# A change to a kernel

A Trainium2 kernel in Tile. Each change is traced through the code before it is run; then its result is given, and at the end why.

## The inputs

From the reference program:

~~~python
D_MODEL = 1024
BATCH = 1
SEQ = 512
DEPTH = 1
EPS = 1e-6
A_GROUPS = 8
A_GROUP_DIM = D_MODEL // A_GROUPS
A_WIDTH = A_GROUPS * A_GROUP_DIM
CHUNK = 128
B_HEADS = 8
B_HEAD_DIM = D_MODEL // 16
B_V_DIM = 2 * B_HEAD_DIM
QK_WIDTH = B_HEADS * 2 * B_HEAD_DIM
B_WIDTH = B_HEADS * B_V_DIM
Q_BLOCK = 128
IN_COLS = 2 * A_WIDTH + 2 * QK_WIDTH + B_WIDTH
N_GROUPS = 4
EXPERTS_PER_GROUP = 8
N_EXPERTS = N_GROUPS * EXPERTS_PER_GROUP
TOP_K = 2
D_EXPERT = D_MODEL // 4
MOE_BLOCK = 128
CHUNK_2 = 64
SB_BLOCK = 128
DN_HEADS = 4
DN_DK = 128
DN_DV = 128
DN_CONV = 4
SB_HEADS = 8
SB_DH = 64
DN_WIDTH = DN_HEADS * DN_DV
SB_WIDTH = SB_HEADS * SB_DH
N_BRANCH = 2
A_QKV1 = 2 * DN_HEADS * DN_DK + DN_WIDTH
A_Z1 = A_QKV1 + DN_WIDTH
A_B1 = A_Z1 + DN_HEADS
A_A1 = A_B1 + DN_HEADS
B_QKV1 = A_A1 + 3 * SB_WIDTH
B_Z1 = B_QKV1 + SB_WIDTH
G1 = B_Z1 + N_BRANCH * D_MODEL
PROJ_WIDTH = G1
_drawn_inputs = setup_inputs
def setup_inputs(seed=0):
    out = dict(first_inputs(seed))
    for name, value in second_inputs(seed + 1).items():
        if name != "x":
            out[name + "_2"] = value
    return out
def setup_inputs(seed=0):
    import zlib
    import numpy as np
    out = dict(_drawn_inputs(seed))
    spreads = {}
    factors = {'v_norm_g': 3.841,
     'b_s': 3.051,
     'q_norm_g': 4.395,
     'k_norm_g': 2.943,
     'lambda_k1': 5.281,
     'lambda_q2': 5.657,
     'sub_norm_g': 4.047,
     'b_gate': 3.865,
     'b_rg': 6.009,
     'b_re': 4.889,
     'norm_gain_2': 5.877,
     'b_gate_2': 8.0,
     'dn_out_gain_2': 8.0,
     'sb_q_gain_2': 8.0,
     'sb_k_gain_2': 8.0}
    for name, (base, spread) in spreads.items():
        noise = np.random.default_rng([zlib.crc32(name.encode()), seed]).standard_normal(out[name].shape)
        drawn = base * np.exp(spread * noise) if base else spread * noise
        out[name] = __import__('jax').numpy.asarray(drawn.astype(out[name].dtype))
    for name, factor in factors.items():
        out[name] = (out[name] * factor).astype(out[name].dtype)
    return out
~~~

## The kernel

This version passes the check below. Parts that the changes do not touch are left out, as marked.

~~~python
import math
from contextlib import ExitStack, contextmanager, nullcontext
import concourse.bass as bass
import concourse.tile as tile
from concourse import mybir
from concourse._compat import with_exitstack
from concourse.masks import make_identity
F = mybir.dt.float32
R = mybir.dt.float32r
I32 = mybir.dt.int32
BF = mybir.dt.bfloat16
AF = mybir.ActivationFunctionType
OP = mybir.AluOpType
AX = mybir.AxisListType
PSUM = bass.MemoryType.PSUM
P = 128
# ... lines 17 to 23 left out
    K.tc.cur_priority = value
    yield
    K.tc.cur_priority = old
def rsqrt_newton(K, out, src, scale, n, tag):
    eng = K.nc.vector
# ... lines 29 to 31 left out
    eng.tensor_scalar(v, src, scale, EPS, op0=OP.mult, op1=OP.add)
    ti = t.bitcast(I32)
    eng.tensor_scalar(ti, v.bitcast(I32), 1, None, op0=OP.logical_shift_right)
    eng.tensor_scalar(y.bitcast(I32), ti, -1.0, float(0x5F3759DF), op0=OP.mult, op1=OP.add)
    for it in range(3):
        eng.scalar_tensor_tensor(t, y, -0.5, y, op0=OP.mult, op1=OP.mult)
        eng.tensor_mul(t, t, v)
        last = eng.scalar_tensor_tensor(out if it == 2 else y, t, 1.5, y, op0=OP.add, op1=OP.mult)
# ... lines 40 to 54 stand in the diff
    return parts
def dense(K, xs, W, n0, nk, evac, name, stationary="x", width=512, hook=None):
    nc = K.nc
    raws = load_w(K, W, n0, width, nk, name, hook)
    acc = [K.psd.tile([P, 512], F, name=f"acc_{name}_{t}", tag="acc") for t in range(4)]
    for k in range(0, nk, 2):
        wH = K.wp.tile([P, 2, width], R, name=f"wH_{name}_{k}", tag="wH", bufs=K.nwh)
        wL = K.wp.tile([P, 2, width], R, name=f"wL_{name}_{k}", tag="wL", bufs=K.nwh)
        split_plain(K, wH, wL, raws[k // 4][:, k % 4:k % 4 + 2], nc.gpsimd if k // 2 in K.pool_split else None)
        for kk in range(2):
            d = k + kk
            H, L = xs(d)
            for t in range(4):
                ts = slice(t * P, t * P + P)
                s, e = d == 0, d == nk - 1
                if stationary == "x":
                    nc.tensor.matmul(acc[t][:, :width], H[:, ts], wH[:, kk], start=s, stop=False)
                    nc.tensor.matmul(acc[t][:, :width], H[:, ts], wL[:, kk], start=False, stop=False)
# ... lines 73 to 79 left out
def transpose_x(K, x, rcol, gcol, hs, name):
    nc = K.nc
    src = [K.t8.tile([P, 4, 512], F, name=f"xn_{name}{n}", tag="t8") for n in range(2)]
# ... lines 83 to 85 left out
    for d in range(8):
        ps = K.psb.tile([P, 512], F, name=f"psT_{name}_{d}", tag="b", bufs=3)
        for t in range(4):
            nc.tensor.transpose(ps[:, t * P:t * P + P], src[d // 4][:, t, (d % 4) * P:(d % 4) * P + P], K.ident)
        H, L = hs(d)
        split_scaled(K, H, L, ps, gcol[:, d:d + 1])
def row_rms(K, src, out, name, both=False):
    nc = K.nc
    ss = K.sm.tile([P, 4, 2], F, name=f"ss_{name}", tag="ss")
    for t in range(4):
        for half in range(2):
            junk = K.sp.tile([P, 512], F, name=f"junk_{name}_{half}_{t}", tag=("junk", "jo")[half if both else 0],
                             bufs=(2, 1)[half if both else 0])
            if both and half:
                nc.vector.tensor_tensor_reduce(out=junk, in0=src[half][:, t], in1=src[half][:, t], op0=OP.mult, op1=OP.add,
                                               scale=1.0, scalar=0.0, accum_out=ss[:, t, half:half + 1])
# ... lines 102 to 116 left out
        K.c_off[key] = (cols, off)
        off += n
    ps = K.psb.tile([P, P], F, name=f"ps_cc{name}", tag="b", bufs=3)
    nc.tensor.transpose(ps, rows, K.ident)
    nc.vector.tensor_copy(cols, ps)
def consts_early(K, I):
    K.ident = K.cp.tile([P, P], F, name="ident")
    make_identity(K.nc, K.ident)
    K.c_off = {}
# ... lines 126 to 128 left out
    K.cc = colf
# ... lines 130 to 142 left out
def alibi(K):
    nc = K.nc
    base_i = K.sp.tile([P, 512], I32, name="base_i", tag="junk", bufs=2)
    nc.gpsimd.iota(base_i, [[1, 512]], base=-384, channel_multiplier=-1)
    base = K.cp.tile([P, 512], F, name="alibi")
# ... lines 148 to 151 left out
def neg_lambda(K, I):
    nc = K.nc
    lamv = K.sp.tile([P, 4, 64], F, name="lamv", tag="junk", bufs=2)
    for j, nm in enumerate(("lambda_q1", "lambda_k1", "lambda_q2", "lambda_k2")):
        nc.sync.dma_start(lamv[:, j], I[nm].to_broadcast((P, 64)))
    lp = K.sm.tile([P, 2, 64], F, name="lamp")
    nc.vector.tensor_mul(lp, lamv[:, 0::2], lamv[:, 1::2])
# ... lines 159 to 164 stand in the diff
def first_attention(K, I, hs, filler):
    nc = K.nc
    w_in = I["w_in"][0]
    base = K.alibi
    def load_half(hh):
        tok = {}
        ssq = {}
        for nm, n0 in (("q", 2048), ("k", 3072)):
            T = K.t8.tile([P, 4, 512], F, name=f"{nm}tok{hh}", tag="t8")
            ss = K.sm.tile([P, 4, 8], F, name=f"ss{nm}{hh}")
            def ev(t, acc, T=T, ss=ss, nm=nm):
                nc.scalar.copy(T[:, t], acc)
                junk = K.sp.tile([P, 512], F, name=f"jk{nm}{hh}{t}", tag="junk", bufs=2)
                nc.scalar.activation(junk, acc, AF.Square)
                nc.vector.tensor_reduce(ss[:, t], junk.rearrange("p (g d) -> p g d", d=64), axis=AX.X, op=OP.add)
            K.pool_split = (0, 1) if (nm, hh) == ("q", 0) else ()
            dense(K, hs, w_in, n0 + 512 * hh, 8, ev, f"{nm}{hh}")
# ... lines 182 to 190 left out
        V = K.t8.tile([P, 4, 512], F, name=f"vtok{hh}", tag="t8")
# ... lines 192 to 198 left out
    def scores(hh, j, Q, Kt):
        h = 4 * hh + j
        cs = slice(j * P, j * P + P)
        qk = K.t8r.tile([P, 4, 512], R, name=f"qkT{h}", tag="t8r")
        for i, (src, g) in enumerate(((Q, "gq"), (Kt, "gk"))):
# ... lines 204 to 213 left out
        for b in range(4):
# ... lines 215 to 217 left out
            for i, (u, w) in enumerate(((0, 2), (0, 3), (1, 2))):
                for c in range(2):
                    rs = slice(64 * c, 64 * c + 64)
# ... lines 221 to 235 left out
    def mix(st, V, O):
        h, cs, s, rec, coef, offs = st
        pso = K.psb.tile([P, 4, P], F, name=f"pso{h}", tag="ob", bufs=1)
        for b in range(4):
# ... lines 240 to 245 left out
            aT = K.sp.tile([P, 4, P], F, name=f"aT{h}_{b}", tag="aT", bufs=2)
# ... lines 247 to 253 left out
    def finish(hh, O):
        ss = K.sm.tile([P, 4, 4], F, name=f"sso{hh}")
        for t in range(4):
            junk = K.sp.tile([P, 512], F, name=f"jo{hh}{t}", tag="jo", bufs=1)
            nc.scalar.activation(junk, O[:, t], AF.Square)
            nc.vector.tensor_reduce(ss[:, t], junk.rearrange("p (g d) -> p g d", d=P), axis=AX.X, op=OP.add)
        r = K.sm.tile([P, 16], F, name=f"ro{hh}")
        rsqrt_newton(K, r, ss.rearrange("p a b -> p (a b)"), 1.0 / P, 16, f"o{hh}")
        for t in range(4):
            v = O[:, t].rearrange("p (g d) -> p g d", d=P)
            nc.vector.tensor_mul(v, v, r[:, 4 * t:4 * t + 4].unsqueeze(2).to_broadcast((P, 4, P)))
    def yb_half(hh, O):
        H = K.t8.tile([P, 4, 512], R, name=f"ybH{hh}", tag="t8")
        L = K.t8.tile([P, 4, 512], R, name=f"ybL{hh}", tag="t8")
# ... lines 268 to 275 left out
    for hh in range(2):
# ... lines 277 to 279 left out
        if True:
            O = K.t8.tile([P, 4, 512], F, name=f"otok{hh}", tag="t8")
# ... lines 282 to 289 left out
        K.tc.cur_priority = p0 + 20000
# ... lines 291 to 296 left out
        V = K.t8.tile([P, 4, 512], F, name=f"va{n}", tag="t8")
# ... lines 298 to 300 left out
            junk = K.sp.tile([P, 512], F, name=f"jva{n}{t}", tag="junk", bufs=2)
# ... lines 302 to 318 left out
        ps = K.psb.tile([P, 4, P], F, name=f"pswsT{q}", tag="b", bufs=3)
# ... lines 320 to 335 left out
        H = K.t8.tile([P, 4, 512], R, name=f"yaH{n}", tag="t8")
        L = K.t8.tile([P, 4, 512], R, name=f"yaL{n}", tag="t8")
# ... lines 338 to 364 left out
        H = K.t8.tile([P, 4, 512], R, name=f"mH_{bkey}{n}", tag="t8")
        L = K.t8.tile([P, 4, 512], R, name=f"mL_{bkey}{n}", tag="t8")
# ... lines 367 to 372 left out
def first_block(K, I, dbg):
# ... lines 374 to 377 left out
        t = K.t8.tile([P, 4, 512], F, name=f"x{half}", tag="t8")
# ... lines 379 to 382 left out
    K.alibi = alibi(K)
# ... lines 384 to 386 left out
    for half in range(2):
        h.append((K.t8.tile([P, 4, 512], R, name=f"hH{half}", tag="t8"),
                  K.t8.tile([P, 4, 512], R, name=f"hL{half}", tag="t8")))
# ... lines 390 to 404 left out
def out_and_logits(K, I, m, xr):
    nc = K.nc
    wr = K.cp.tile([P, 8, 36], F, name="wr")
    K.br = K.cp.tile([P, 36], F, name="br")
# ... lines 409 to 414 left out
    gg = K.t8r.tile([P, 2, 1024], F, name="g2b", tag="t8r")
    K.g2b = gg[:, 0]
    nc.scalar.dma_start(K.g2b, I["norm2_g"].to_broadcast((P, 1024)))
    G2 = K.t8r.tile([P, 2, 1024], F, name="G2", tag="t8r")
    K.Gs = [G2[:, 0], G2[:, 1], gg[:, 1]]
    for G in K.Gs:
        nc.gpsimd.memset(G, 0.0)
    K.h2d = K.dp.tile([512, 1024], F, name="x1d")
    K.ss2 = K.sm.tile([P, 4, 2], F, name="ss_n2")
    K.pre = {}
    def prefetch(e):
        K.pre[e] = moe_weights(K, I, e)
    x1, K.lgh = [], []
    for n in range(2):
        xo = K.t8.tile([P, 4, 512], F, name=f"x1_{n}", tag="t8")
# ... lines 430 to 447 left out
        for t in range(4):
            junk = K.sp.tile([P, 512], F, name=f"jn2{n}{t}", tag="jo", bufs=1)
            nc.scalar.activation(junk, xo[:, t], AF.Square, accum_out=K.ss2[:, t, n:n + 1])
# ... lines 451 to 457 left out
        psl = [K.psd.tile([P, 512], F, name=f"pslog{n}{t}", tag="acc") for t in range(4)]
        for d in range(4):
            for t in range(4):
                nc.tensor.matmul(psl[t][:, :36], xT[:, d, t * P:t * P + P], wr[:, 4 * n + d], start=(d == 0), stop=(d == 3))
        for t in range(4):
            if n:
                with K.tc.issue_after(rdone.ins):
                    nc.vector.tensor_add(lgh[:, t], K.lgh[:, t], psl[t][:, :36])
# ... lines 466 to 472 stand in the diff
    nc, V = K.nc, K.nc.vector
    it = K.sp.tile([P, 2, P], I32, name="it", tag="junk", bufs=2)
    nc.gpsimd.iota(it[:, 0], [[1, P]], base=0, channel_multiplier=0)
    nc.gpsimd.iota(it[:, 1, 0:1], [[0, 1]], base=0, channel_multiplier=1)
    nc.gpsimd.iota(it[:, 1, 1:9], [[1, 8]], base=-8, channel_multiplier=0)
    K.slot = K.cp.tile([P, P], F, name="slot")
    V.tensor_copy(K.slot, it[:, 0])
    K.pj = K.cp.tile([P, 9], F, name="pj")
    V.tensor_copy(K.pj, it[:, 1, 0:9])
    pf = K.pj[:, 0:1]
# ... lines 483 to 489 stand in the diff
    K.ustr = K.cp.tile([P, 2, P], BF, name="ustr")
    V.tensor_sub(K.ustr[:, 0], K.uinc, K.ident)
    V.tensor_copy(K.ustr[:, 1], K.ones)
    K.JJ = K.cp.tile([P, 64], F, name="JJ")
    V.tensor_add(K.JJ, K.ident[:, 0:64], K.ident[:, 64:128])
def router(K):
# ... lines 496 to 499 left out
    def tmp(*shape):
        nonlocal off
        n = 1
        for v in shape:
            n *= v
        a = scr[:, off:off + n]
        off += n
        if len(shape) == 2:
            a = a.rearrange("p (a b) -> p a b", b=shape[1])
        elif len(shape) == 3:
            a = a.rearrange("p (a b c) -> p a b c", b=shape[1], c=shape[2])
        return a
    V = nc.vector
    def bc(a, shape):
        return a.to_broadcast((P,) + shape)
# ... lines 515 to 520 left out
        V.tensor_reduce(mx, src, axis=AX.X, op=OP.max)
        V.tensor_tensor(oh, src, bc(mx.unsqueeze(3), (4, g, n)), op=OP.is_equal)
        V.tensor_mul(oh, oh, bc(jf[:, :n].unsqueeze(1).unsqueeze(1), (4, g, n)))
        V.tensor_reduce(fi, oh, axis=AX.X, op=OP.min)
        V.tensor_tensor(oh, oh, bc(fi.unsqueeze(3), (4, g, n)), op=OP.is_equal)
# ... lines 526 to 531 left out
    V.scalar_tensor_tensor(le2, oh1, NEG, le, op0=OP.mult, op1=OP.add)
# ... lines 533 to 535 left out
    E1, E2 = oh1, oh2
    V.tensor_mul(E1, E1, bc(og.unsqueeze(3), (4, 4, 8)))
    V.tensor_mul(E2, E2, bc(og.unsqueeze(3), (4, 4, 8)))
    M = K.sm.tile([P, 5, 32], BF, name="Mcount")
    Mv = M[:, 0:4].rearrange("p t e -> p (t e)")
    E1f, E2f = (a.rearrange("p t g e -> p (t g e)") for a in (E1, E2))
    V.tensor_add(Mv, E1f, E2f)
    pre = K.sm.tile([P, 5, 32], BF, name="precount")
    V.memset(pre[:, 0], 0.0)
    for t in range(4):
        V.tensor_add(pre[:, t + 1], pre[:, t], M[:, t])
    psp = K.psb.tile([P, 5, 32], F, name="pspos", tag="b", bufs=3)
    nc.tensor.matmul(psp[:, 0:4], K.ustr[:, 0], M[:, 0:4], start=True, stop=False)
    nc.tensor.matmul(psp[:, 0:4], K.ustr[:, 1], pre[:, 0:4], start=False, stop=True)
    nc.tensor.matmul(psp[:, 4], K.ustr[:, 1], pre[:, 4], start=True, stop=True)
    K.posm = K.cp.tile([P, 4, 32], F, name="posm")
# ... lines 552 to 581 stand in the diff
    K.mxi = K.cp.tile([P, 1], I32, name="mxi")
    V.tensor_copy(K.mxi, mxc)
    eg = tmp(4, 4)
    with K.tc.issue_after(done):
        V.tensor_sub(eg, lg[:, :, 0:4], bc(gm, (4, 4)))
    nc.scalar.activation(eg, eg, AF.Exp)
    gate = tmp(4)
    V.tensor_reduce(gate, eg, axis=AX.X, op=OP.add)
    V.reciprocal(gate, gate)
    d12, e2 = tmp(4, 4), tmp(4)
    with K.tc.issue_after(done):
        V.tensor_sub(d12, m2, m1)
    V.tensor_mul(d12, d12, og)
    V.tensor_reduce(e2, d12, axis=AX.X, op=OP.add)
    nc.scalar.activation(e2, e2, AF.Exp)
# ... lines 597 to 617 stand in the diff
        def src(w):
            return I[w][0][bass.ds(e, 1)].rearrange("o a b -> (o a) b")
        nm = "d"
    else:
        def src(w):
            return I[w][0][e]
        nm = str(e)
    w13 = []
    for q in range(2):
        t = K.t8.tile([P, 4, 512], F, name=f"w13_{nm}_{q}", tag="t8")
        for j, w in enumerate(("w1", "w3")):
            nc.sync.dma_start(t[:, :, 256 * j:256 * j + 256],
                              src(w)[512 * q:512 * q + 512, :].rearrange("(p c) n -> p c n", p=P))
        w13.append(t)
    if dyn or e % 3 == 2:
        w2 = K.wp.tile([P, 2, 1024], F, name=f"w2_{nm}", tag="raw", bufs=K.nraw)
    else:
        w2 = K.t8.tile([P, 2, 1024], F, name=f"w2_{nm}", tag="t8")
    nc.sync.dma_start(w2, src("w2").rearrange("(c p) n -> p c n", p=P))
    return w13, w2
def gather_rows(K, G, idx):
# ... lines 639 to 652 stand in the diff
        for d in range(4):
            nc.tensor.transpose(ps[:, d].rearrange("p a b -> p (a b)"), G[:, 512 * q + d:512 * q + 512:4], K.ident)
        H, L = S[:, 4 * q:4 * q + 4, :, 0], S[:, 4 * q:4 * q + 4, :, 1]
# ... lines 656 to 668 stand in the diff
                st = S[:, d, j].rearrange("p a b -> p (a b)")
                nc.tensor.matmul(a, st, wH[:, kk], start=(d == 0), stop=False)
                mm = nc.tensor.matmul(a, st, wL[:, kk], start=False, stop=(d == 7))
        K.last_in = mm
        if mid is not None and k == 2:
            with K.tc.issue_after(spl.ins), K.tc.issue_after(mm.ins):
                mid()
# ... lines 676 to 682 stand in the diff
        th = K.sp.tile([P, 2, 64], F, name=f"th{nm}{j}", tag="th", bufs=2)
        nc.scalar.activation(th, pm[:, 0:2], AF.Tanh, scale=0.5)
        hid = K.sp.tile([P, 2, 64], F, name=f"hid{nm}{j}", tag="hid", bufs=2)
        nc.vector.scalar_tensor_tensor(th, th, 1.0, pm[:, 0:2], op0=OP.add, op1=OP.mult)
        nc.vector.scalar_tensor_tensor(hid, th, 0.5, pm[:, 2:4], op0=OP.mult, op1=OP.mult)
        out.append(hid)
    return out
def expert_out(K, po, j, hid, w2):
    for n in range(2):
# ... lines 692 to 796 stand in the diff
    K.ones = c.tile([P, P], F, name="ones")
    nc.gpsimd.memset(K.ones, 1.0)
    K.uinc = c.tile([P, P], F, name="uinc")
    nc.gpsimd.affine_select(out=K.uinc, in_=K.ones, pattern=[[1, P]], base=0, channel_multiplier=-1,
                            compare_op=OP.is_ge, fill=0.0)
    up = K.sp.tile([P, P], F, name="upper", tag="junk", bufs=2)
    nc.vector.tensor_sub(up, K.uinc, K.ident)
    K.negm = c.tile([P, 2, P], BF, name="negm")
    nc.vector.tensor_copy(K.negm[:, 0], K.ident)
    nc.vector.tensor_scalar(K.negm[:, 1], up, -NEG, NEG, op0=OP.mult, op1=OP.add)
    xi = K.sp.tile([P, 2, P], I32, name="xi", tag="jo", bufs=1)
# ... lines 808 to 812 left out
    lm = [K.sp.tile([P, 4, P], F, name=f"lm{i}", tag="aT", bufs=2) for i in range(2)]
# ... lines 814 to 818 left out
    K.mask0 = c.tile([P, 2, P], F, name="mask0")
    K.maskl = c.tile([P, 4, P // 2], F, name="maskl")
    nc.vector.tensor_copy(K.mask0[:, 0], lm[0])
    for l0, n in ((0, 4), (4, 1)):
        ps = K.psb.tile([P, n, P], F, name=f"ps_lm{l0}", tag="b", bufs=3)
# ... lines 824 to 832 left out
    K.ntri = c.tile([P, 2, P], R, name="ntri")
# ... lines 834 to 839 left out
def delta_inputs(K, I, hs, W):
# ... lines 841 to 843 left out
    for ti, nm in enumerate(("k", "q", "v")):
# ... lines 845 to 847 left out
        T = K.t8.tile([P, 4, 512], F, name=f"tok2{nm}", tag="t8")
        def ev(h, acc, nm=nm, U=U, T=T, col0=col0, ti=ti):
# ... lines 850 to 855 left out
                nc.vector.scalar_tensor_tensor(y, U[:, h, j:j + 512], K.cc("cw", 12 * j + j0), y, op0=OP.mult, op1=OP.add)
            nc.scalar.activation(th, y, AF.Tanh, scale=0.5)
            nc.vector.scalar_tensor_tensor(y, th, 1.0, y, op0=OP.add, op1=OP.mult)
            ps = K.psb.tile([P, 4, P], F, name=f"psc{nm}{h}", tag="b", bufs=3)
            for t in range(4):
                nc.tensor.transpose(ps[:, t], y[:, t * P:t * P + P], K.ident)
            dst = T[:, :, h * P:h * P + P]
            if nm == "v":
                nc.scalar.activation(dst, ps, AF.Copy, scale=0.5)
            else:
                nc.scalar.copy(dst, ps)
                nc.scalar.activation(th.rearrange("p (t d) -> p t d", d=P), ps, AF.Square)
                nc.vector.tensor_reduce(ss[:, ti, :, h], th.rearrange("p (t d) -> p t d", d=P), axis=AX.X, op=OP.add)
        K.pool_split = (0, 1) if nm == "k" else (1, 3)
        dense(K, hs, W, col0, 8, ev, f"a{nm}", stationary="w")
        tok[nm] = T
    r = K.sm.tile([P, 2, 16], F, name="rqk")
    rsqrt_newton(K, r.rearrange("p a b -> p (a b)"), ss.rearrange("p a t h -> p (a t h)"), 0.25, 32, "qk2")
    nc.vector.tensor_scalar_mul(r[:, 0], r[:, 0], 0.5)
    nc.vector.tensor_scalar_mul(r[:, 1], r[:, 1], 0.5 * 128 ** -0.5)
# ... lines 876 to 888 stand in the diff
    nc.scalar.activation(l, a, AF.Abs)
    nc.scalar.activation(l, l, AF.Exp, scale=-1.0)
    nc.scalar.activation(l, l, AF.Ln, bias=1.0)
    g = K.sm.tile([P, 4, 4], F, name="gdel")
    nc.vector.scalar_tensor_tensor(g, a, 0.0, l, op0=OP.max, op1=OP.add)
    nc.vector.scalar_tensor_tensor(g, g, -1.0, al[:, 0:1].to_broadcast((P, 4, 4)), op0=OP.mult, op1=OP.mult)
    gf = g.rearrange("p t h -> p (t h)")
    ps = K.psb.tile([P, 2, 16], F, name="psgc", tag="b", bufs=3)
# ... lines 897 to 903 left out
    nc.scalar.activation(ex, ex, AF.Exp)
# ... lines 905 to 907 left out
def delta_prep(K, t, tok, r, dg, qT, kqT):
# ... lines 909 to 918 left out
    for src, dst in ((kn, kT), (qn, qT[:, t])):
        ps = K.psb.tile([P, 4, P], F, name=f"pskT{t}", tag="b", bufs=3)
# ... lines 921 to 933 left out
    nc.scalar.activation(DL, DL, AF.Exp, scale=-1.0)
# ... lines 935 to 946 left out
    MT, T, Tt, X = (W5[:, i] for i in range(4))
# ... lines 948 to 967 left out
    def out(st, nm, tag="b", bufs=3):
        ps = K.psb.tile([P, 4, P // 2], F, name=f"ps{nm}{st['t']}_{lb}", tag=tag, bufs=bufs)
        return ps.rearrange("p h (n b) -> p h n b", b=2 ** lb)
    vs = []
    for st in sts:
        MT, T, Tt, X = (st["W5"][:, i] for i in (0, 1, 2, 3 + lb % 2))
# ... lines 974 to 981 left out
    for st, Te, To, Xe, X, Tt in vs:
# ... lines 983 to 986 left out
    for st, Te, To, Xe, X, Tt in vs:
# ... lines 988 to 994 left out
    def out(st, nm, tag="b", bufs=3):
        return K.psb.tile([P, 4, b], F, name=f"ps{nm}{st['t']}c{b}", tag=tag, bufs=bufs)
# ... lines 997 to 1001 left out
        MT, T, Tt, X = (st["W5"][:, i] for i in range(4))
# ... lines 1003 to 1016 left out
        MT, T, Tt, X = (st["W5"][:, i] for i in range(4))
# ... lines 1018 to 1038 left out
    S = None
# ... lines 1040 to 1053 left out
        po = K.psb.tile([P, 4, P], F, name=f"pso2{t}", tag="b", bufs=3)
# ... lines 1055 to 1079 left out
    for i, (src, gk) in enumerate(((Q, "gsq"), (Kt, "gsk"))):
        ps = K.psb.tile([P, 512], F, name=f"psqkb{c2}_{i}", tag="b", bufs=3)
# ... lines 1082 to 1085 left out
def stick_keep(K, h, qk):
    nc = K.nc
    hh = h % 2
    rs = slice(64 * hh, 64 * hh + 64)
    HL = K.sp.tile([P, 2, 1280], R, name=f"spHL{h}", tag="s", bufs=2)
    LS = K.sp.tile([P, 1280], F, name=f"LS{h}", tag="kbe", bufs=2)
    for i, (k0, k1) in enumerate(GROUPS):
# ... lines 1093 to 1096 left out
        for kb in range(k0, k1):
            zk = pz[:, OFFS[kb] - OFFS[k0]:OFFS[kb + 1] - OFFS[k0]]
            ks, qs = slice(kb * P, kb * P + P), slice(kb * P, 512)
# ... lines 1100 to 1104 left out
        sp = K.sp.tile([P, 512], F, name=f"sp{h}_{k0}", tag=("cth", "kT")[(3 * h + i) % 2], bufs=2)[:, :n]
# ... lines 1106 to 1111 left out
        K.ln_last = nc.scalar.activation(l, l, AF.Ln, bias=1.0)
        nc.vector.scalar_tensor_tensor(sp, z, 0.0, l, op0=OP.max, op1=OP.add)
# ... lines 1114 to 1116 left out
def stick_mix(K, h, st, po, V):
    nc = K.nc
    HL, LS = st
    hh = h % 2
    for k0, k1 in GROUPS:
# ... lines 1122 to 1138 left out
def stick(K, Q, Kt, V, zb):
    qks = {0: stick_qk(K, 0, Q, Kt)}
    st = stick_keep(K, 0, qks[0])
    for h in range(8):
# ... lines 1143 to 1148 left out
        if h % 2 == 0:
            po = K.psb.tile([P, 512], F, name=f"psob{h}", tag="ob", bufs=1)
        stick_mix(K, h, cur, po, V)
        if h % 2:
            K.nc.vector.scalar_tensor_tensor(zb[:, h // 2], po, 0.5, zb[:, h // 2], op0=OP.mult, op1=OP.mult)
def second_block(K, I, x2, x2d):
    nc = K.nc
# ... lines 1156 to 1161 stand in the diff
    for half in range(2):
        h.append((K.t8.tile([P, 4, 512], R, name=f"h3H{half}", tag="t8"),
                  K.t8.tile([P, 4, 512], R, name=f"h3L{half}", tag="t8")))
# ... lines 1165 to 1171 stand in the diff
    def sq(i, t, src):
        junk = K.sp.tile([P, 512], F, name=f"jb{i}{t}", tag="junk", bufs=2)
        nc.scalar.activation(junk, src, AF.Square)
        nc.vector.tensor_reduce(ssb[:, i, t], junk.rearrange("p (g d) -> p g d", d=64), axis=AX.X, op=OP.add)
    Q = K.t8.tile([P, 4, 512], F, name="qbtok", tag="t8")
    def evA(t, acc):
        nc.vector.tensor_copy(BA[:, t], acc[:, 0:8])
        nc.scalar.copy(Q[:, t, 0:252], acc[:, 8:260])
    def evB(t, acc):
        nc.scalar.copy(Q[:, t, 252:512], acc[:, 0:260])
        sq(0, t, Q[:, t])
    dense(K, hs, W, 2048, 8, evA, "qbA", width=260)
    dg = delta_gates(K, I, BA)
    dense(K, hs, W, 2308, 8, evB, "qbB", width=260)
    qT = K.t8.tile([P, 4, 4, P], F, name="qT2", tag="t8")
    wT, kqT = (K.t8r.tile([P, 4, 4, P], F, name=nm, tag="t8r") for nm in ("wT2", "kqT2"))
    p0 = K.tc.cur_priority
    K.tc.cur_priority = p0 + 10000
# ... lines 1190 to 1194 left out
    V = K.t8.tile([P, 4, 512], F, name="vbtok", tag="t8")
# ... lines 1196 to 1203 left out
        Z = K.t8.tile([P, 4, 512], F, name=nm, tag="t8")
# ... lines 1205 to 1209 left out
        dense(K, hs, W, n0, 8, ev, nm, stationary="w")
        return Z
    def silu2_unit(n0, nm):
        z = K.t8.tile([P, 4, 512], F, name=nm, tag="t8")
        def evz(t, acc):
            th = K.sp.tile([P, 512], F, name=f"t{nm}{t}", tag="junk", bufs=2)
            K.tanh_last = nc.scalar.activation(th, acc, AF.Tanh, scale=0.5)
            nc.vector.scalar_tensor_tensor(z[:, t], th, 1.0, acc, op0=OP.add, op1=OP.mult)
        dense(K, hs, W, n0, 8, evz, nm, stationary="w")
        return z
    za = silu2_unit(1536, "za")
    with prio(K, p0):
# ... lines 1222 to 1229 left out
        O = tok["q"]
        delta_scan(K, tok, dg, qT, wT, kqT, O)
        sso = K.sm.tile([P, 16], F, name="sso2")
        for t in range(4):
            junk = K.sp.tile([P, 512], F, name=f"jo2{t}", tag="kT", bufs=2)
# ... lines 1235 to 1247 left out
    K.tc.cur_priority = p0 + 20000
    with prio(K, p0 + 30000):
        K.pool_split = (1, 3)
        gates = {(n, br): raw_unit(4104 + 1024 * br + 512 * n, f"gr{n}{br}") for n, br in ((0, 0), (0, 1), (1, 0))}
    K.pool_split = ()
    stick(K, Q, Kt, V, zb)
    K.tc.cur_priority = p0 + 40000
    K.act_mark = K.ln_last
# ... lines 1256 to 1262 left out
    for nm, z in (("oa", za), ("ob", zb)):
        H = K.t8.tile([P, 4, 512], R, name=f"{nm}H", tag="t8")
        L = K.t8.tile([P, 4, 512], R, name=f"{nm}L", tag="t8")
# ... lines 1266 to 1269 left out
    for n in range(2):
# ... lines 1271 to 1273 left out
        ms.append(m)
    m = split_merged(K, ms, "bg2")
    out = []
    for n in range(2):
        xo = K.t8.tile([P, 4, 512], F, name=f"xo{n}", tag="t8")
        nc.gpsimd.dma_start(xo, x2d.rearrange("(t p) d -> p t d", p=P)[:, :, 512 * n:512 * n + 512])
        def ev(t, acc):
            nc.vector.tensor_add(xo[:, t], acc, xo[:, t])
        dense(K, sel(m), I["w_out_2"][0], 512 * n, 8, ev, f"o2{n}")
        out.append(xo)
    return out
@with_exitstack
def body(ctx: ExitStack, tc, I, O, dbg=None):
    K = Ctx()
# ... lines 1288 to 1294 stand in the diff
    K.t8 = ctx.enter_context(tc.tile_pool(name="t8", bufs=12))
    K.t8r = ctx.enter_context(tc.tile_pool(name="t8r", bufs=2))
    K.psd = ctx.enter_context(tc.tile_pool(name="psd", bufs=4, space=PSUM))
    K.psb = ctx.enter_context(tc.tile_pool(name="psb", bufs=3, space=PSUM))
    K.dp = ctx.enter_context(tc.tile_pool(name="dp", bufs=1, space=bass.MemoryType.DRAM))
    def tok(ap):
        return ap.rearrange("(t p) d -> p t d", p=P)
    def load(name):
        xs = []
        for n in range(2):
            xo = K.t8.tile([P, 4, 512], F, name=f"ld{n}", tag="t8")
            nc.sync.dma_start(xo, tok(I[name])[:, :, 512 * n:512 * n + 512])
            xs.append(xo)
# ... lines 1308 to 1311 left out
    with ExitStack() as s1:
        K.sm = s1.enter_context(tc.tile_pool(name="sm", bufs=1))
        K.sp = s1.enter_context(tc.tile_pool(name="sp", bufs=2))
# ... lines 1315 to 1327 left out
    K.sm = ctx.enter_context(tc.tile_pool(name="sm2", bufs=1))
    K.sp = ctx.enter_context(tc.tile_pool(name="sp2", bufs=2))
# ... lines 1330 to 1351 left out
~~~

## The check

Each version is built for the chip and then run in the instruction-level simulator with its race detector on. The run must end, and the outputs must be finite and agree with the reference within bounds. A version can fail by a data race, a semaphore race, a deadlock, NaN or inf, wrong values, a read of memory that it has not written, or a refusal by the build. The simulator fills memory that was never written with NaN and refuses most reads of bytes that still belong to an earlier tile. Tile gives a tile its slot at its first write; tiles of one tag take their slots in the order in which the code first writes them, while other ready work may be reordered; a deadlock over slots is found when the kernel is built.

## Change 1, to the kernel above

~~~diff
--- before.py
+++ after.py
@@ -40,15 +40,17 @@
     return last
 def split_scaled(K, H, L, src, gain):
     K.nc.scalar.activation(H, src, AF.Copy, scale=gain)
-    K.nc.vector.scalar_tensor_tensor(L, src, gain, H.bitcast(F), op0=OP.mult, op1=OP.subtract)
+    return K.nc.vector.scalar_tensor_tensor(L, src, gain, H.bitcast(F), op0=OP.mult, op1=OP.subtract)
 def split_plain(K, H, L, src, eng=None):
-    K.nc.scalar.copy(H, src)
+    with K.tc.issue_after(K.h_after.ins) if K.h_after is not None else nullcontext():
+        K.last_h = K.nc.scalar.copy(H, src)
     return (eng or K.nc.vector).tensor_sub(L, src, H.bitcast(F))
 def load_w(K, W, n0, width, nk, name, hook=None):
     parts = []
     for q in range(0, nk, 4):
         raw = K.wp.tile([P, 4, width], F, name=f"raw_{name}_{q}", tag="raw", bufs=K.nraw)
-        K.nc.sync.dma_start(raw, W[q * P:(q + 4) * P, n0:n0 + width].rearrange("(c p) n -> p c n", p=P))
+        with K.tc.issue_after(K.load_after.ins) if K.load_after is not None else nullcontext():
+            K.nc.sync.dma_start(raw, W[q * P:(q + 4) * P, n0:n0 + width].rearrange("(c p) n -> p c n", p=P))
         parts.append(raw)
         if q == 0 and hook is not None:
             hook()
@@ -159,6 +161,10 @@
     ls = K.sm.tile([P, 2], F, name="lams")
     nc.vector.tensor_reduce(ls, lp, axis=AX.X, op=OP.add)
     nc.scalar.activation(ls, ls, AF.Exp)
+    K.alog = K.cp.tile([P, 2, 4], F, name="alog")
+    for j, nm in enumerate(("a_log_2", "dt_bias_2")):
+        nc.sync.dma_start(K.alog[:, j], I[nm].to_broadcast((P, 4)))
+    nc.scalar.activation(K.alog[:, 0], K.alog[:, 0], AF.Exp)
     nlam = K.sm.tile([P, 1], F, name="nlam")
     nc.vector.scalar_tensor_tensor(nlam, ls[:, 1:2], -0.2, ls[:, 0:1], op0=OP.add, op1=OP.subtract)
     return nlam
@@ -466,7 +472,10 @@
             else:
                 nc.scalar.copy(lgh[:, t], psl[t][:, :36])
         K.lgh = lgh
-        nc.sync.dma_start(K.h2d.rearrange("(t p) d -> p t d", p=P)[:, :, 512 * n:512 * n + 512], xo)
+        for q in range(0, 4, 2):
+            xg = K.sp.tile([P, 2, 512], F, name=f"x1g{n}{q}", tag="aT", bufs=2)
+            nc.gpsimd.tensor_mul(xg, xo[:, q:q + 2], K.g2b[:, 512 * n:512 * n + 512].unsqueeze(1).to_broadcast((P, 2, 512)))
+            nc.sync.dma_start(K.h2d.rearrange("(t p) d -> p t d", p=P)[:, q:q + 2, 512 * n:512 * n + 512], xg)
         x1.append(xo)
     return x1
 def router_consts(K):
@@ -483,7 +492,7 @@
     K.mh = K.cp.tile([P, 2], F, name="mh")
     V.tensor_scalar(K.mh[:, 0:1], pf, 64.0, None, op0=OP.is_lt)
     V.tensor_scalar(K.mh[:, 1:2], pf, 64.0, None, op0=OP.is_ge)
-    K.Cb = K.cp.tile([P, 4, 16, 7], BF, name="Cb")
+    K.Cb = K.cp.tile([P, 4, 16, 11], BF, name="Cb")
     V.tensor_copy(K.Cb[:, :, :, 0], pf.unsqueeze(2).to_broadcast((P, 4, 16)))
     for t in range(4):
         V.memset(K.Cb[:, t, :, 1], float(t - 32))
@@ -552,30 +561,40 @@
     big = tmp(4, 32)
     V.tensor_scalar(big.rearrange("p t e -> p (t e)"), Mv, -1.0e6, 1.0e6, op0=OP.mult, op1=OP.add)
     V.tensor_add(K.posm, big, psp[:, 0:4])
-    V.tensor_copy(K.Cb[:, :, :, 2:4], E2.rearrange("p t g e -> p t (g e)").rearrange("p t (k j) -> p t k j", j=2))
+    def parts(src, out, n, eng):
+        for i in range(3):
+            eng.tensor_copy(out(i), src if n is None else bc(src.unsqueeze(2), (4, n)))
+            if i < 2:
+                eng.tensor_sub(src, src, out(i) if n is None else out(i)[:, :, 0])
     rp = tmp(4)
     nc.gpsimd.tensor_copy(rp, r2)
-    for i in range(3):
-        nc.gpsimd.tensor_copy(K.Cb[:, :, :, 4 + i], bc(rp.unsqueeze(2), (4, 16)))
-        if i < 2:
-            nc.gpsimd.tensor_sub(rp, rp, K.Cb[:, :, 0, 4 + i])
+    parts(rp, lambda i: K.Cb[:, :, :, 2 + i], 16, nc.gpsimd)
     K.gi = K.cp.tile([P, 16], I32, name="gi")
-    K.ti = K.cp.tile([P, 16], I32, name="ti")
     K.rs = K.cp.tile([P, 16], F, name="rslot")
-    def dispatch(k0, nk):
-        psd = K.psb.tile([P, nk, 7], F, name=f"psdisp{k0}", tag="b", bufs=3)
+    K.cs = K.cp.tile([P, 16], F, name="cslot")
+    K.rd = K.cp.tile([P, 2, 16], F, name="rdup")
+    def dispatch(k0, nk, c0, c1):
+        nco = c1 - c0
+        psd = K.psb.tile([P, nk, nco], F, name=f"psdisp{k0}_{c0}", tag="b", bufs=3)
         for k in range(k0, k0 + nk):
-            D = K.sp.tile([P, 4, 2, 64], BF, name=f"D{k}", tag="junk", bufs=2)
-            V.tensor_tensor(D, K.posm[:, :, 2 * k:2 * k + 2].unsqueeze(3).to_broadcast((P, 4, 2, 64)),
-                            K.slot[:, 0:64].unsqueeze(1).unsqueeze(1).to_broadcast((P, 4, 2, 64)), op=OP.is_equal)
+            D = one_hot(K, k)
             for t in range(4):
-                nc.tensor.matmul(psd[:, k - k0], D[:, t].rearrange("p a b -> p (a b)"), K.Cb[:, t, k],
+                nc.tensor.matmul(psd[:, k - k0], D[:, t].rearrange("p a b -> p (a b)"), K.Cb[:, t, k, c0:c1],
                                  start=(t == 0), stop=(t == 3))
-        sb = K.sm.tile([P, nk, 7], F, name=f"sbd{k0}")
-        V.tensor_copy(sb, psd)
-        return slot_index(K, sb, K.gi[:, k0:k0 + nk], K.ti[:, k0:k0 + nk], K.rs[:, k0:k0 + nk], nk, f"{k0}")
+        sb = K.sm.tile([P, nk, nco], F, name=f"sbd{k0}_{c0}")
+        last = V.tensor_copy(sb, psd)
+        ks = slice(k0, k0 + nk)
+        if c0 == 0:
+            last = slot_index(K, sb, K.gi[:, ks], K.rs[:, ks], nk, f"{k0}")
+            dup_rows(K, K.rd[:, :, ks], K.rs[:, ks], f"{k0}")
+        if c1 == 11:
+            w = K.sm.tile([P, nk, 2], F, name=f"sw{k0}")
+            V.tensor_reduce(w, sb[:, :, 5 - c0:11 - c0].rearrange("p k (j i) -> p k j i", i=3), axis=AX.X, op=OP.add)
+            V.tensor_scalar(w[:, :, 0], w[:, :, 0], K.mh[:, 0:1], None, op0=OP.mult)
+            V.scalar_tensor_tensor(K.cs[:, ks], w[:, :, 1], K.mh[:, 1:2], w[:, :, 0], op0=OP.mult, op1=OP.add)
+        return last
     K.dispatch = dispatch
-    done = dispatch(0, 2).ins
+    done = dispatch(0, 2, 0, 5).ins
     mxc = tmp(1)
     with K.tc.issue_after(done):
         V.tensor_reduce(mxc, psp[:, 4], axis=AX.X, op=OP.max)
@@ -597,21 +616,38 @@
     den = tmp(4)
     V.tensor_scalar_add(den, e2, 1.0)
     V.reciprocal(den, den)
-    K.cw = K.cp.tile([P, 2, 4], F, name="cw")
-    V.tensor_mul(K.cw[:, 0], gate, den)
-    V.tensor_mul(K.cw[:, 1], K.cw[:, 0], e2)
-def slot_index(K, sb, gi, ti, rs, nk, nm):
+    cw = tmp(2, 4)
+    V.tensor_mul(cw[:, 0], gate, den)
+    V.tensor_mul(cw[:, 1], cw[:, 0], e2)
+    K.ce = K.cp.tile([P, 4, 32], F, name="ce")
+    c2 = tmp(4, 32)
+    for i, (o, E) in enumerate(((K.ce, E1), (c2, E2))):
+        V.tensor_mul(o, E.rearrange("p t g e -> p t (g e)"), bc(cw[:, i].unsqueeze(2), (4, 32)))
+    V.tensor_add(K.ce, K.ce, c2)
+    V.tensor_copy(c2, K.ce)
+    parts(c2.rearrange("p t (k j) -> p t k j", j=2), lambda i: K.Cb[:, :, :, 5 + i:11:3], None, V)
+def one_hot(K, k):
+    D = K.sp.tile([P, 4, 2, 64], BF, name=f"D{k}", tag="junk", bufs=2)
+    K.nc.vector.tensor_tensor(D, K.posm[:, :, 2 * k:2 * k + 2].unsqueeze(3).to_broadcast((P, 4, 2, 64)),
+                              K.slot[:, 0:64].unsqueeze(1).unsqueeze(1).to_broadcast((P, 4, 2, 64)), op=OP.is_equal)
+    return D
+def slot_index(K, sb, gi, rs, nk, nm):
     V = K.nc.vector
-    f = K.sm.tile([P, 2, nk], F, name=f"sidx{nm}")
-    V.scalar_tensor_tensor(f[:, 0], sb[:, :, 1], 128.0, sb[:, :, 0], op0=OP.mult, op1=OP.add)
-    V.tensor_scalar(f[:, 0], f[:, 0], 1.0, 4096.0, op0=OP.mult, op1=OP.add)
-    V.tensor_copy(gi, f[:, 0])
-    V.tensor_add(rs, sb[:, :, 4], sb[:, :, 5])
-    V.tensor_add(rs, rs, sb[:, :, 6])
-    V.tensor_scalar(f[:, 1], sb[:, :, 2], K.mh[:, 0:1], None, op0=OP.mult)
-    V.scalar_tensor_tensor(f[:, 1], sb[:, :, 3], K.mh[:, 1:2], f[:, 1], op0=OP.mult, op1=OP.add)
-    V.scalar_tensor_tensor(f[:, 1], f[:, 0], 2.0, f[:, 1], op0=OP.mult, op1=OP.add)
-    return V.tensor_copy(ti, f[:, 1])
+    f = K.sm.tile([P, nk], F, name=f"sidx{nm}")
+    V.scalar_tensor_tensor(f, sb[:, :, 1], 128.0, sb[:, :, 0], op0=OP.mult, op1=OP.add)
+    V.tensor_scalar(f, f, 1.0, 4096.0, op0=OP.mult, op1=OP.add)
+    last = V.tensor_copy(gi, f)
+    V.tensor_add(rs, sb[:, :, 2], sb[:, :, 3])
+    V.tensor_add(rs, rs, sb[:, :, 4])
+    return last
+def dup_rows(K, rd, rs, nm):
+    nc = K.nc
+    ps = K.psb.tile([P, 2, rs.shape[1]], F, name=f"psrd{nm}", tag="b", bufs=3)
+    for j in range(2):
+        for h in range(2):
+            nc.tensor.matmul(ps[64 * h:64 * h + 64, j], K.ident[:, 64 * j:64 * j + 64], rs, start=True, stop=True,
+                             tile_position=(0, 64 * h))
+    nc.vector.tensor_copy(rd, ps)
 def moe_weights(K, I, e, dyn=False):
     nc = K.nc
     if dyn:
@@ -639,14 +675,8 @@
     K.nc.gpsimd.indirect_dma_start(out=G, out_offset=None, in_=K.h2d[:, :],
                                    in_offset=bass.IndirectOffsetOnAxis(ap=idx, axis=0),
                                    bounds_check=511, oob_is_err=False)
-def scatter_rows(K, Y, idx):
-    K.nc.gpsimd.indirect_dma_start(out=K.yd[:, :], out_offset=bass.IndirectOffsetOnAxis(ap=idx, axis=0),
-                                   in_=Y, in_offset=None, bounds_check=1023, oob_is_err=False)
-def pack_rows(K, G, rs, nm):
-    nc = K.nc
-    for q in range(2):
-        h = slice(512 * q, 512 * q + 512)
-        nc.vector.scalar_tensor_tensor(G[:, h], G[:, h], rs, K.g2b[:, h], op0=OP.mult, op1=OP.mult)
+def pack_rows(K, G, nm):
+    nc = K.nc
     S = K.sp.tile([P, 8, 2, 2, 64], R, name=f"S{nm}", tag="s", bufs=2)
     for q in range(2):
         ps = K.psb.tile([P, 4, 2, 64], F, name=f"psG{nm}{q}", tag="b", bufs=3)
@@ -656,13 +686,14 @@
         nc.scalar.copy(H, ps)
         nc.vector.tensor_sub(L, ps, H.bitcast(F))
     return S
-def expert_in(K, S, js, w13, nm, mid=None):
+def expert_in(K, S, js, w13, rd, nm, mid=None):
     nc = K.nc
     acc = [K.psd.tile([P, 512], F, name=f"acc_e{nm}{j}", tag="acc") for j in js]
     for k in range(0, 8, 2):
         wH = K.wp.tile([P, 2, 512], R, name=f"ewH{nm}_{k}", tag="wH", bufs=K.nwh)
         wL = K.wp.tile([P, 2, 512], R, name=f"ewL{nm}_{k}", tag="wL", bufs=K.nwh)
-        K.last_split = spl = split_plain(K, wH, wL, w13[k // 4][:, k % 4:k % 4 + 2])
+        K.last_split = spl = split_plain(K, wH, wL, w13[k // 4][:, k % 4:k % 4 + 2],
+                                         nc.gpsimd if k // 2 in K.pool_split else None)
         for kk in range(2):
             d = k + kk
             for a, j in zip(acc, js):
@@ -676,7 +707,7 @@
     out = []
     for a, j in zip(acc, js):
         pre = K.sp.tile([P, 512], F, name=f"pre{nm}{j}", tag="bias", bufs=2)
-        nc.scalar.copy(pre, a)
+        nc.scalar.activation(pre, a, AF.Copy, scale=rd[:, j:j + 1])
         pm = K.psb.tile([P, 4, 64], F, name=f"pm{nm}{j}", tag="b", bufs=3)
         for f in range(4):
             nc.tensor.matmul(pm[:, f], pre[:, f * P:f * P + P], K.JJ, start=True, stop=True)
@@ -692,105 +723,121 @@
         for f in range(2):
             K.nc.tensor.matmul(po[n][64 * j:64 * j + 64], hid[:, f], w2[:, f, 512 * n:512 * n + 512],
                                start=(f == 0), stop=(f == 1), tile_position=(0, 64 * j))
+def slot_map(K, D, nm):
+    nc = K.nc
+    ps = K.psb.tile([P, 512], BF, name=f"psD{nm}", tag="b", bufs=3)
+    for t in range(4):
+        nc.tensor.transpose(ps[:, t * P:t * P + P], D[:, t].rearrange("p a b -> p (a b)"), K.negm[:, 0])
+    DT = K.sp.tile([P, 512], R, name=f"DT{nm}", tag="jo", bufs=1)
+    nc.scalar.copy(DT, ps)
+    return DT
+def split_out(K, po, cs, nm):
+    H, L = (K.sp.tile([P, 2, 512], R, name=f"Y{c}{nm}", tag="aT", bufs=2) for c in "HL")
+    for n in range(2):
+        split_scaled(K, H[:, n], L[:, n], po[n], cs)
+    return H, L
+def combine(K, H, L, DT, x, nm):
+    nc = K.nc
+    for t in range(4):
+        for n in range(2):
+            acc = K.psb.tile([P, 512], F, name=f"psc{nm}{t}{n}", tag=("b", "ob")[n], bufs=(3, 1)[n])
+            nc.tensor.matmul(acc, DT[:, t * P:t * P + P], H[:, n], start=True, stop=False)
+            nc.tensor.matmul(acc, DT[:, t * P:t * P + P], L[:, n], start=False, stop=True)
+            nc.vector.tensor_add(x[n][:, t], x[n][:, t], acc)
+def experts(K, S, w, rd, nm, mids):
+    hid = []
+    for j in range(2):
+        hid += expert_in(K, S, [j], w[j][0], rd, f"{nm}{j}_", mids[j])
+        if j == 0 and K.after_in is not None:
+            K.after_in()
+    po = [K.psd.tile([P, 512], F, name=f"po{nm}_{n}", tag="acc") for n in range(2)]
+    for j in range(2):
+        expert_out(K, po, j, hid[j], w[j][1])
+    return po
 def moe(K, I, x1):
     nc, tc = K.nc, K.tc
     pre = K.pre
-    for e in range(2, 5):
-        pre[e] = moe_weights(K, I, e)
+    pre[2] = moe_weights(K, I, 2)
     router(K)
-    K.yd = K.dp.tile([1024, 1024], F, name="yd")
-    def finish(po, Y, idx):
-        nc.scalar.copy(Y[:, 0:512], po[0])
-        nc.vector.tensor_copy(Y[:, 512:1024], po[1])
-        scatter_rows(K, Y, idx)
-    def out_tiles(nm):
-        po = [K.psd.tile([P, 512], F, name=f"po{nm}_{n}", tag="acc") for n in range(2)]
-        Y = K.sp.tile([P, 1024], F, name=f"Y{nm}", tag="aT", bufs=2)
-        return po, Y
     for k in range(2):
         gather_rows(K, K.Gs[k], K.gi[:, k:k + 1])
-    K.dispatch(2, 4)
+    overflow(K, I, K.Gs[2], x1)
+    K.dispatch(2, 4, 0, 11)
     gather_rows(K, K.Gs[2], K.gi[:, 2:3])
-    Ss = {}
+    Ss, DTs = {}, {}
     def pack(k):
-        Ss[k] = pack_rows(K, K.Gs[k % 3], K.rs[:, k:k + 1], str(k))
+        Ss[k] = pack_rows(K, K.Gs[k % 3], str(k))
         if k + 3 < 16:
             gather_rows(K, K.Gs[k % 3], K.gi[:, k + 3:k + 4])
     pack(0)
+    K.after_in = None
     for k in range(16):
-        ws, hid = [], []
-        for j in range(2):
-            e = 2 * k + j
-            w13, w2 = pre[e] if e in pre else moe_weights(K, I, e)
-            mid = (lambda: pack(k + 1)) if j and k < 15 else None
-            hid += expert_in(K, Ss[k], [j], w13, f"{e}_", mid)
-            ws.append(w2)
-            if e in (0, 2):
-                with tc.issue_after(K.last_split.ins):
-                    K.dispatch(6 + 5 * (e // 2), 5)
-        po, Y = out_tiles(str(k))
-        with tc.issue_after(K.last_in.ins) if k == 15 else nullcontext():
-            for j in range(2):
-                expert_out(K, po, j, hid[j], ws[j])
-        finish(po, Y, K.ti[:, k:k + 1])
-    x2 = []
-    for n in range(2):
-        xo = K.t8.tile([P, 4, 512], F, name=f"x2_{n}", tag="t8")
-        nc.sync.dma_start(xo, K.h2d.rearrange("(t p) d -> p t d", p=P)[:, :, 512 * n:512 * n + 512])
-        x2.append(xo)
-    overflow(K, I, K.Gs[0], out_tiles, finish)
-    yv = K.yd.rearrange("(t p i) d -> t p i d", p=P, i=2)
-    for t in range(4):
-        y = K.t8.tile([P, 2, 1024], F, name=f"yl{t}", tag="t8")
-        nc.sync.dma_start(y, yv[t])
-        for n in range(2):
-            for i in range(2):
-                nc.vector.scalar_tensor_tensor(x2[n][:, t], y[:, i, 512 * n:512 * n + 512], K.cw[:, i, t:t + 1],
-                                               x2[n][:, t], op0=OP.mult, op1=OP.add)
-    return x2
-def overflow(K, I, G, out_tiles, finish):
+        w = [pre[e] if e in pre else moe_weights(K, I, e) for e in (2 * k, 2 * k + 1)]
+        def mid(j):
+            if j == 0:
+                if k == 0:
+                    K.dispatch(0, 2, 5, 11)
+                if k < 2:
+                    K.dispatch(6 + 5 * k, 5, 0, 11)
+            else:
+                if k < 15:
+                    pack(k + 1)
+                DTs[k] = slot_map(K, one_hot(K, k), f"{k}")
+        po = experts(K, Ss[k], w, K.rd[:, :, k], f"{k}", [lambda: mid(0), lambda: mid(1)])
+        H, L = split_out(K, po, K.cs[:, k:k + 1], f"{k}")
+        if k < 15:
+            K.after_in = lambda H=H, L=L, k=k: combine(K, H, L, DTs[k], x1, f"{k}")
+        else:
+            combine(K, H, L, DTs[k], x1, f"{k}")
+    return x1
+def overflow(K, I, G, x1):
     nc, tc = K.nc, K.tc
+    V = nc.vector
     pd = K.dp.tile([32, P, 4, 2], F, name="posd")
-    both = K.sp.tile([P, 32, 4, 2], F, name="posb", tag="ovf", bufs=1)
-    nc.vector.tensor_copy(both[:, :, :, 0], K.posm.rearrange("p t e -> p e t"))
-    nc.vector.tensor_copy(both[:, :, :, 1].rearrange("p (k j) t -> p k j t", j=2),
-                          K.Cb[:, :, :, 2:4].rearrange("p t k j -> p k j t"))
     rv = nc.values_load(K.mxi[0:1, 0:1], min_val=0, max_val=512)
     with tc.If(rv > 64):
+        both = K.sp.tile([P, 32, 4, 2], F, name="posb", tag="ovf", bufs=1)
+        V.tensor_copy(both[:, :, :, 0], K.posm.rearrange("p t e -> p e t"))
+        V.tensor_copy(both[:, :, :, 1], K.ce.rearrange("p t e -> p e t"))
         nc.sync.dma_start(pd.rearrange("e p t i -> p e t i"), both)
         roff = K.cp.tile([P, 1], F, name="roff")
-        nc.vector.memset(roff, -64.0)
+        V.memset(roff, -64.0)
         with tc.For_i(0, 4) as r:
             with tc.For_i(0, 32) as e:
                 pe = K.sp.tile([P, 4, 2], F, name="pe", tag="ovp", bufs=1)
                 nc.sync.dma_start(pe, pd[bass.ds(e, 1)].rearrange("o p t i -> (o p) t i"))
-                nc.vector.tensor_scalar(pe[:, :, 0], pe[:, :, 0], roff, None, op0=OP.add)
-                C = K.sp.tile([P, 4, 7], BF, name="ovC", tag="ovC", bufs=1)
-                nc.vector.tensor_copy(C[:, :, 4:7], K.Cb[:, :, 0, 4:7])
-                nc.vector.tensor_copy(C[:, :, 0:2], K.Cb[:, :, 0, 0:2])
-                nc.vector.tensor_copy(C[:, :, 2], pe[:, :, 1])
-                nc.vector.tensor_copy(C[:, :, 3], pe[:, :, 1])
-                D = K.sp.tile([P, 4, P], BF, name="ovD", tag="aT", bufs=2)
-                nc.vector.tensor_tensor(D, pe[:, :, 0:1].to_broadcast((P, 4, P)),
-                                        K.slot.unsqueeze(1).to_broadcast((P, 4, P)), op=OP.is_equal)
-                ps = K.psb.tile([P, 1, 7], F, name="ovps", tag="b", bufs=3)
+                V.tensor_scalar(pe[:, :, 0], pe[:, :, 0], roff, None, op0=OP.add)
+                C = K.sp.tile([P, 4, 8], BF, name="ovC", tag="ovC", bufs=1)
+                V.tensor_copy(C[:, :, 0:5], K.Cb[:, :, 0, 0:5])
+                for i in range(3):
+                    V.tensor_copy(C[:, :, 5 + i], pe[:, :, 1])
+                    V.tensor_sub(pe[:, :, 1], pe[:, :, 1], C[:, :, 5 + i])
+                D = K.sp.tile([P, 4, 2, 64], BF, name="ovD", tag="junk", bufs=2)
+                V.tensor_tensor(D.rearrange("p t a b -> p t (a b)"), pe[:, :, 0:1].to_broadcast((P, 4, P)),
+                                K.slot.unsqueeze(1).to_broadcast((P, 4, P)), op=OP.is_equal)
+                ps = K.psb.tile([P, 1, 8], F, name="ovps", tag="b", bufs=3)
                 for t in range(4):
-                    nc.tensor.matmul(ps[:, 0], D[:, t], C[:, t], start=(t == 0), stop=(t == 3))
-                sb = K.sm.tile([P, 1, 7], F, name="ovsb")
-                nc.vector.tensor_copy(sb, ps)
+                    nc.tensor.matmul(ps[:, 0], D[:, t].rearrange("p a b -> p (a b)"), C[:, t], start=(t == 0), stop=(t == 3))
+                sb = K.sm.tile([P, 1, 8], F, name="ovsb")
+                V.tensor_copy(sb, ps)
                 gi = K.sm.tile([P, 1], I32, name="ovgi")
-                ti = K.sm.tile([P, 1], I32, name="ovti")
                 rs = K.sm.tile([P, 1], F, name="ovrs")
-                slot_index(K, sb, gi, ti, rs, 1, "ov")
+                slot_index(K, sb, gi, rs, 1, "ov")
+                rd = K.sm.tile([P, 2, 1], F, name="ovrd")
+                dup_rows(K, rd, rs, "ov")
+                cs = K.sm.tile([P, 1], F, name="ovcs")
+                V.tensor_reduce(cs, sb[:, 0, 5:8], axis=AX.X, op=OP.add)
                 gather_rows(K, G, gi)
-                S = pack_rows(K, G, rs, "ov")
+                S = pack_rows(K, G, "ov")
                 w13, w2 = moe_weights(K, I, e, dyn=True)
-                hid = expert_in(K, S, [0, 1], w13, "ov")
-                po, Y = out_tiles("ov")
+                hid = expert_in(K, S, [0, 1], w13, rd[:, :, 0], "ov")
+                po = [K.psd.tile([P, 512], F, name=f"poov_{n}", tag="acc") for n in range(2)]
                 for j in range(2):
                     expert_out(K, po, j, hid[j], w2)
-                finish(po, Y, ti)
-            nc.vector.tensor_scalar(roff, roff, -128.0, None, op0=OP.add)
+                DT = slot_map(K, D, "ov")
+                H, L = split_out(K, po, cs, "ov")
+                combine(K, H, L, DT, x1, "ov")
+            V.tensor_scalar(roff, roff, -128.0, None, op0=OP.add)
 def consts2(K):
     nc = K.nc
     c = K.cp
@@ -876,13 +923,10 @@
     return tok, r
 def delta_gates(K, I, BA):
     nc = K.nc
-    al = K.sm.tile([P, 2, 4], F, name="alog")
-    nc.scalar.dma_start(al[:, 0], I["a_log_2"].to_broadcast((P, 4)))
-    nc.scalar.dma_start(al[:, 1], I["dt_bias_2"].to_broadcast((P, 4)))
+    al = K.alog
     beta = K.sm.tile([P, 4, 4], F, name="beta")
     nc.scalar.activation(beta, BA[:, :, 0:4], AF.Tanh, scale=0.5)
     nc.vector.tensor_scalar(beta, beta, 0.5, 0.5, op0=OP.mult, op1=OP.add)
-    nc.scalar.activation(al[:, 0], al[:, 0], AF.Exp)
     a = K.sm.tile([P, 4, 4], F, name="adt")
     nc.vector.tensor_add(a, BA[:, :, 4:8], al[:, 1:2].to_broadcast((P, 4, 4)))
     l = K.sm.tile([P, 4, 4], F, name="lsp")
@@ -1156,6 +1200,7 @@
     W = I["w_in_2"][0]
     r3 = K.sm.tile([P, 4], F, name="r3")
     row_rms(K, x2, r3, "n3")
+    K.h_after = K.sq_last
     for n in range(2):
         nc.sync.dma_start(x2d.rearrange("(t p) d -> p t d", p=P)[:, :, 512 * n:512 * n + 512], x2[n])
     h = []
@@ -1165,7 +1210,7 @@
     hs = sel(h)
     transpose_x(K, x2, r3, K.cc("g3", 0, 8), hs, "h3")
     tok, r = delta_inputs(K, I, hs, W)
-    K.pool_split = ()
+    K.pool_split, K.load_after, K.h_after = (), None, None
     BA = K.sm.tile([P, 4, 8], F, name="BA")
     bt = {}
     ssb = K.sm.tile([P, 2, 4, 8], F, name="ssb")
@@ -1288,7 +1333,7 @@
     K.tc, K.nc = tc, tc.nc
     nc = tc.nc
     K.nraw, K.nwh = 2, 2
-    K.act_mark = None
+    K.act_mark = K.load_after = K.h_after = None
     K.pool_split = ()
     K.cp = ctx.enter_context(tc.tile_pool(name="cp", bufs=1))
     K.wp = ctx.enter_context(tc.tile_pool(name="wp", bufs=2))
~~~

### Trace

1. The hunks in order.
- `split_scaled` returns its last op. `split_plain` and `load_w` gain optional `issue_after`.
- `neg_lambda` loads `K.alog` into `cp`.
- `out_and_logits` stores `xo*g2b` to `K.h2d` through `xg` (tag `aT`).
- `K.Cb` grows from 7 to 11 columns. `dispatch` takes a column range.
- New `K.cs`, `K.rd`, `K.ce`, `one_hot` and `dup_rows`. `ti`, `cw` and `yd` go.
- `pack_rows` loses its scaling, and `expert_in` scales by `rd`.
- New `slot_map`, `split_out`, `combine`, `experts`. `moe` accumulates into `x1`.
- `overflow` moves before the main loop. `alog` leaves `delta_gates`. `h_after` is set in `second_block`.

2. Columns of `Cb`. 0 and 1 hold p and t-32. `parts(rp, ...)` writes 2, 3, 4. The second `parts` writes `5 + i:11:3`: i=0 gives 5,8; i=1 gives 6,9; i=2 gives 7,10. So 5..7 is the even expert and 8..10 the odd one. The reduce over `"p k (j i) -> p k j i", i=3` reads exactly those groups. With c0=5 the slice is 0:6 of a 6-wide `sb`; with c0=0 it is 5:11 of 11. Both fit.

3. Does a dispatch read columns before they are written? `dispatch(0, 2, 0, 5)` runs in the router before 5..10 exist, but its matmul takes `c0:c1` = 0:5, already written. `dispatch(0, 2, 5, 11)` comes from `mid(0)` at k=0, after `router(K)`. `dispatch(2, 4, 0, 11)` also follows the router. The ranges 0-1, 2-5, 6-10 and 11-15 cover all sixteen `gi`, `rs`, `rd` and `cs`.

4. Are the indices ready for the gathers? `pack(0)` gathers 3, `pack(1)` 4, `pack(2)` 5, all from dispatch(2,4). `pack(3)` runs at k=2 and gathers 6, dispatched at k=0. `pack(8)` runs at k=7 and gathers 11, dispatched at k=1. `cs[0:2]` is first read by `split_out` after `experts` of k=0, while its writer is in `mid(0)` of k=0. Order holds.

5. Is the moved row scale right? `S[:, d, j]` is 64 H slots then 64 L slots, so accumulator rows p and p+64 both belong to slot 64j+p. `dup_rows` writes `ps[64h:64h+64, j]` = `ident[:, 64j:64j+64].T @ rs` = rs[64j..64j+63] for both h. `rd[:, j:j+1]` is thus correct on both halves before `K.JJ` adds them. The four matmuls have `start=True` on one bank. The Trainium skill's PSUM page says `first_mm` clears bits and not data, and nothing here accumulates, so all columns survive. Both operands are fp32, and the output starts at 0 or 64 to match `tile_position`.

6. Empty slots. Their index is 0+4096, beyond `bounds_check=511`, so the `G` row stays as it was: zero from `memset`, or an older finite row. `rs`=0 makes `pre` zero and `cs`=0 makes H and L zero. `g2b` is now inside `h2d`, so the product x·g2·rs is the same with the factors reordered. No NaN source appears.

7. `slot_map`: `psD` is BF, and its input `D` and `negm[:, 0]` (identity) are BF, as a transpose needs. The 128-column pieces are even and word-aligned, so the paired 2-byte writes of the PSUM page land in place. Who writes `negm` first? `consts2`, which also makes `K.uinc`; `router_consts` reads `K.uinc`, so `consts2` precedes it. `DT` is [slot, token], and `DT.T @ H` gives token rows. H and L are R like DT. The output is one 2 KiB bank.

8. Slots of `jo` (1) and `aT` (2). At k, `mid(1)` writes `DT_k`; `split_out` writes H_k and L_k, both `aT` slots. At k+1, `after_in` runs `combine(k)` after expert j=0, before `mid(1)` writes `DT_{k+1}`, and before the next `split_out`. The lambda binds `H=H, L=L, k=k`. At k=15 `after_in` does combine(14), then the `else` does combine(15). No cycle. `ovD` uses `junk`, and nothing else in the loop body takes `junk` before `slot_map`.

9. PSUM: acc 4, b 3, ob 1 make 8 banks. In the main loop `acc` needs 1+1+2 tiles; in overflow 2+2. `combine` takes b and ob alternately, each freed by the `tensor_add`. ACT and DVE both read `po[n]` in `split_out`, but the L op also reads H, so it follows the ACT write.

10. Does the If block starve on `t8`? Live tiles: x1 2, e=0 3, e=1 3, e=2 2 (its w2 is in `raw`), sum 10. The dynamic w13 adds 2, making 12 of 12. Dynamic w2 takes the second `raw` of at least 2. The cut to `pre[2]` alone makes this fit. In the main loop a pair needs up to 6 slots and only waits for the preceding pair, whose compute needs nothing later.

11. Overflow arithmetic. `roff` starts at -64, so slots cover 64..191, then steps by 128, past 512. The main one-hot covers 0..63 only. `C` holds 5 columns plus the 3 parts of the weight, and `sb[:, 0, 5:8]` is summed. `rd[:, :, 0]` is [P,2], with js 0 and 1 matching slots 64j. `posb` is written inside the If before its DMA.

12. `x1` updates. `x1` feeds `xg` and then `h2d`; `combine` writes it in place later, and `h2d` holds the old value, so gathers see the pre-MoE rows. DVE adds take one PSUM input. `xg` on GpSimd reads only SBUF.

13. Combining weights. `ce` = E1·cw0 + E2·cw1; E1 and E2 are disjoint one-hots. Three bf16 parts carry fp32 precision. `cw` and `c2` take 136 more floats of `scr`; its size is in left-out lines, so this stays open.

14. `alog`: [P,2,4], exp applied to row 0 once, and the old exp is removed. `al[:, 0:1]` and `al[:, 1:2]` have the old shapes. `load_after` is only ever None. `K.h_after = K.sq_last` needs a name set in left-out lines, presumably inside `row_rms`. The edge puts weight copies after squares that need no weights, so there is no cycle. It is cleared after `delta_inputs`.

15. Space: `cp` grows by `Cb` 512, `ce` 512, `rd` 128 and `alog` 32 bytes, less `cw`; `sm` grows by a few hundred. The widest `aT` stays 4096 bytes. Growth is small.

16. No fault follows from the printed lines. The riskiest new access is the deferred `combine` reading `DTs[k]` from the single `jo` slot; it is closed by `after_in` running before `mid(1)` of the next pair. The tight `t8` count closes at 12. What remains is the unseen size of `scr` and the setter of `sq_last`. The forecast is a pass.

Verdict before the run: it passes the check (chance of passing: 82 in 100).

### Result

The version passed the check.

## Why change 1 passed

A near version read memory that it had not written, or went out of bounds:

~~~text
RuntimeError: Attempt to read data for sbuf tensor cslot_4389 (id: 494) accessed memory that's uninitialized
~~~

From that version to this one:

~~~diff
--- before.py
+++ after.py
@@ -776,8 +776,8 @@
         def mid(j):
             if j == 0:
+                if k == 0:
+                    K.dispatch(0, 2, 5, 11)
                 if k < 2:
                     K.dispatch(6 + 5 * k, 5, 0, 11)
-                if k == 1:
-                    K.dispatch(0, 2, 5, 11)
             else:
                 if k < 15:
~~~

The easiest break is the combine weight of the first pair. `dispatch(0, 2, 0, 5)` has `c1` 5, so its `if c1 == 11:` branch is skipped and `K.cs[:, 0:2]` stays unwritten. That call fills only `gi`, `rs` and `rd`. The sole writer of those two columns is `K.dispatch(0, 2, 5, 11)`. In this version it runs in `mid(0)` under `if k == 0:`, inside `experts` of pair 0. `split_out(K, po, K.cs[:, k:k + 1], f"{k}")` is issued after `experts` returns, so the write precedes the read and Tile orders the two.

The near version put the same call under `if k == 1:`. `split_out` of pair 0 then comes first in the code and reads `cslot` column 0 with no earlier writer. The message names `cslot` as uninitialized. It does not name the reading instruction; likely it is the ScalarE copy in `split_scaled`, which takes the column as its scale. `K.cs[:, 2:6]` comes from `dispatch(2, 4, 0, 11)` and the rest from the calls with 5 slots, all before their pairs. The deciding rule is the checker's refusal of never-written bytes, shown by the message, together with program order in the code.

On a chip. No chip run of this version is shown, and a pass in the simulator leaves that open.

The trace in hindsight. The forecast was right. Step 4 decided it: it names `mid(0)` of k=0 as the writer of `cs[0:2]`, ahead of `split_out`, the very order that the near version breaks. Step 16 ranks the `DTs[k]` read as riskiest; the near run shows the `cs` order breaking under a small move. Steps 13 and 14 left the size of `scr` and the setter of `K.sq_last` open, and the pass settles both for the build. "`load_after` is only ever None" rests on printed lines alone, as does the prefetch set of experts 0 and 1 in step 10.

To carry over. When a table fill is split by column range and one part is deferred into a loop hook, find for each output column the call that writes it and check that this call comes in the code before the first read of it.
